# A change to a kernel

A Trainium2 kernel in raw Bass. Each change is traced through the code before it is run; then its result is given, and at the end why.

## The inputs

From the reference program:

~~~python
D_MODEL = 1024
BATCH = 1
SEQ = 1024
DEPTH = 1
ML_H = 4
ML_HD = D_MODEL // 8
ML_W = ML_H * ML_HD
ML_CONV = 4
ML_CHUNK = 64
ATT_H = 8
ATT_KV = 2
ATT_HD = 64
ATT_W = ATT_H * ATT_HD
WINDOW = 128
ATT_BLOCK = WINDOW
ROPE_THETA = 10000.0
MIX_W = ML_W + ATT_W
IN_COLS = 4 * ML_W + 2 * ML_H + ATT_W + 2 * ATT_KV * ATT_HD
D_FF = 2816
FFN_CONV = 3
N_MOD = 6
RMS_EPS = 1e-6
HEAD_DIM = 64
N_Q_HEADS = 8
N_KV_HEADS = 2
Q_PER_KV = N_Q_HEADS // N_KV_HEADS
ATTN_WIDTH = N_Q_HEADS * HEAD_DIM
KV_WIDTH = N_KV_HEADS * HEAD_DIM
ROPE_PAIRS = HEAD_DIM // 4
Q_BLOCK = 128
POOL_WINDOWS = (2, 4, 8, 16)
N_POOL_GROUPS = len(POOL_WINDOWS)
POOL_WIDTH = D_MODEL - ATTN_WIDTH
POOL_GROUP_DIM = POOL_WIDTH // N_POOL_GROUPS
MIX_WIDTH = ATTN_WIDTH + POOL_WIDTH
IN_WIDTH = ATTN_WIDTH + 2 * KV_WIDTH + POOL_WIDTH
D_FF_2 = ((8 * D_MODEL // 3 + 255) // 256) * 256
GRID_W = 64
EPS = 1e-6
_drawn_inputs = setup_inputs
def setup_inputs(seed=0):
    out = dict(first_inputs(seed))
    for name, value in second_inputs(seed + 1).items():
        if name != "x":
            out[name + "_2"] = value
    return out
def setup_inputs(seed=0):
    import zlib
    import numpy as np
    out = dict(_drawn_inputs(seed))
    spreads = {}
    factors = {'pre_mix_g': 3.751,
     'ml_conv_b': 8.0,
     'ml_i_b': 200.0,
     'ml_norm_g': 7.46,
     'attn_sinks': 8.0,
     'attn_norm_g': 4.042,
     'post_mix_g': 3.787,
     'pre_ffn_g': 2.773,
     'ffn_conv_b': 6.994,
     'post_ffn_g': 3.962,
     'norm1_g_2': 2.774,
     'q_norm_g_2': 8.0,
     'k_norm_g_2': 8.0,
     'pool_b_2': 6.442,
     'pool_scale_2': 3.127,
     'norm2_g_2': 7.709}
    for name, (base, spread) in spreads.items():
        noise = np.random.default_rng([zlib.crc32(name.encode()), seed]).standard_normal(out[name].shape)
        drawn = base * np.exp(spread * noise) if base else spread * noise
        out[name] = __import__('jax').numpy.asarray(drawn.astype(out[name].dtype))
    for name, factor in factors.items():
        out[name] = (out[name] * factor).astype(out[name].dtype)
    return out
~~~

## The kernel

This version passes the check below. Parts that the changes do not touch are left out, as marked.

~~~python
import math
from contextlib import ExitStack
import concourse.bass as bass
from concourse import mybir
F32 = mybir.dt.float32
F32R = mybir.dt.float32r
ALU = mybir.AluOpType
ACT = mybir.ActivationFunctionType
AX = mybir.AxisListType
P = 128
D = 1024
T = 1024
DK = D // P
NB = T // P
HALF = 512
FF = 2816
FT = FF // P
ML_H = 4
# ... lines 19 to 30 left out
N_FF = 3 * FT
# ... lines 32 to 49 left out
    def __init__(self, off, i=None, per=0):
        self.off, self.i, self.per = off, i, per
    def __add__(self, k):
        return At(self.off + k, self.i, self.per)
    def val(self, mul=1, add=0):
        return self.off * mul + add if self.i is None else self.i * (self.per * mul) + (self.off * mul + add)
# ... lines 56 to 68 left out
    def __init__(self, eng, sem, start):
        self.eng, self.sem, self.n, self.box = eng, sem, start[0], start
# ... lines 71 to 74 left out
    def wait(self, back=0):
# ... lines 76 to 80 left out
def block_kernel(nc, a, out):
    ctx = ExitStack()
    with ctx:
        def sb(name, shape, dt=F32):
            return ctx.enter_context(nc.sbuf_tensor(name, shape, dt))
        sems, cleared = {}, []
        def sem(name):
            if name not in sems:
                sems[name] = cleared.pop() if cleared else ctx.enter_context(nc.semaphore(name))
            return sems[name]
# ... lines 91 to 94 left out
                def _(pool):
                    for n in old:
                        pool.sem_clear(sems[n])
# ... lines 98 to 101 left out
        identF = sb("identF", [P, P])
        onesF = sb("onesF", [P, P])
# ... lines 104 to 107 left out
        selF = sb("selF", [ML_H, ML_H, P])
        small = sb("small", [P, 64])
        identR = sb("identR", [P, P], F32R)
        bandR = sb("bandR", [P, 2, 2 * P], F32R)
        gateR = sb("gateR", [P, 2, DK, 64], F32R)
# ... lines 113 to 118 stand in the diff
        gateF = sb("gateF", [P, DK, 64])
        FREE_KB = 71
        ATT_KB = 6
        with nc.sbuf_tensor("arena_lead", [P, (FREE_KB - 32 - ATT_KB) * 256], F32), \
             nc.sbuf_tensor("query_operand", [P, ATT_KB * 256], F32R) as att_r, \
             nc.sbuf_tensor("hid_hi", [P, 4, T], F32R) as hidhi, \
             nc.sbuf_tensor("hid_lo", [P, 4, T], F32R) as hidlo:
            pass
        arena = sb("arena", [P, FREE_KB * 256])
        def ar(kb, *shape):
            n = 1
            for s in shape:
                n *= s
            v = arena[:, kb * 256:kb * 256 + n]
            if len(shape) == 2:
                return v.rearrange("p (a b) -> p a b", b=shape[1])
            return v
        ps = [ctx.enter_context(nc.psum_tensor(f"ps{i}", [P, T], F32)) for i in range(4)]
        up, down = ps[0:2], ps[2:4]
        x_park = nc.dram_tensor("x_park", (P, DK, T), F32, kind="Internal").ap()
        spill = nc.dram_tensor("spill", (P, 10, T), F32, kind="Internal").ap()
# ... lines 140 to 279 left out
                    def _(pool):
                        pool_prog(pool)
            n_up[0] += n
        def par_col(name, j=0, n=1):
            return par[:, PAR[name] + j:PAR[name] + j + n]
# ... lines 285 to 318 left out
        gbias, eps, sinks_in, csig = small[:, 18:19], small[:, 19:20], small[:, 24:32], small[:, 32:40]
# ... lines 320 to 324 left out
        squares, x_sums = ar(32, DK, T), up[0][:, :]
# ... lines 326 to 478 left out
        LN_EXP, EXP = "natural_log_exp_and_others", "exp_and_others"
# ... lines 480 to 493 left out
            def sp(self, sp):
                if self.park:
                    if self.y is not None:
                        sp.wait_ge(self.x_sum, DK)
                    sp.dma_start(x_park, self.src).then_inc(self.parked, 16)
            def act_rstd(self, act, r):
                nc.scalar.activation(self.rstd[r], self.sums[r], ACT.Ln, bias=eps, scale=1.0 / D).then_inc(self.log_done, 1)
                act.wait_ge(self.log_done, r + 1)
                nc.scalar.activation(self.rstd[r], self.rstd[r], ACT.Exp, scale=-0.5).then_inc(self.rstd_done, 1)
# ... lines 503 to 524 left out
            def pe(self, pe):
                if self.rounds == 2:
                    for k in range(DK):
                        pe.wait_ge(self.sq_done, k + 1)
                        sum_squares(self.sums[1], cbuf[:, k % 2, :], k == 0, k == DK - 1).then_inc(self.sum_done, 1)
# ... lines 530 to 568 left out
        qk, vt = ar(0, DK, T), ar(32, ML_H, T)
        hml = qk[:, 0:ML_H, :]
# ... lines 571 to 575 left out
        late_rows = (6 - ADA_FIRST) * DK
# ... lines 577 to 585 stand in the diff
        tables_in, raw_copied, rotated, rope_step = (sem("rope1_" + x) for x in ("tables", "copied", "rotated", "steps"))
        gate_sum, gate_row, rows_stored = sem("gate_sum"), sem("gate_rows"), sem("gate_rows_stored")
        g_dve, g_act, g_pe = sem("gates_vector"), sem("gates_scalar"), sem("gates_turned")
        gates_out = down[1]
# ... lines 590 to 592 left out
        def chunks(row):
            return row.rearrange("h (c t) -> h c t", t=P)
# ... lines 595 to 600 left out
        with nc.Block("w_in") as block:
# ... lines 602 to 616 left out
            def _(pe):
# ... lines 618 to 636 left out
                for t in range(2, N_IN):
                    pe.wait_ge(up_free, t + 1)
                    product(pe, up[t % 2], At(t))
# ... lines 640 to 651 stand in the diff
                        if seg:
                            pe.wait_ge(late_done, seg)
                        reduce_ada(down[1], seg * DK, late_acc[seg % 2]).then_inc(late_reduced, 1)
            @block.scalar
            def _(act):
# ... lines 657 to 659 left out
                for t in range(N_IN):
# ... lines 661 to 664 left out
                    if kind == "qkv":
                        if t >= 4:
                            act.wait_ge(spilled[t % 4], 16)
                        nc.scalar.activation(c, acc, ACT.Copy).then_inc(up_free, 1)
                        act.wait_ge(up_free, t + 3)
                        act.sem_inc(raw_copied, 1)
                    elif kind == "conv":
                        if t < 10:
                            act.wait_ge(spilled[t % 4], 32 if t >= 8 else 16)
                        nc.scalar.activation(c, acc, ACT.Identity, scale=conv_w(t - 6, 3),
                                             bias=par_col("ml_conv_b", t - 6)).then_inc(tap, 1)
                        act.wait_ge(up_free, t + 3)
# ... lines 677 to 683 stand in the diff
                        act.wait_ge(conv, 8)
                        nc.scalar.activation(c, acc, ACT.Sigmoid).then_inc(up_free, 1)
# ... lines 686 to 691 left out
                    if t == 2:
                        act.wait_ge(g_dve, 4)
# ... lines 694 to 702 left out
            def _(dve):
# ... lines 704 to 747 left out
                for t in range(N_IN):
# ... lines 749 to 758 left out
                    if kind_of(t) == "conv":
                        acc, c = up[t % 2], cbuf[:, t % 4, :]
                        dve.wait_ge(tap, t - 5)
                        for d in (1, 2, 3):
                            if d > 1:
                                dve.wait_ge(conv_step, 2 * (t - 6) + d - 1)
                            nc.vector.scalar_tensor_tensor(out=c[:, d:T], in0=acc[:, 0:T - d], scalar=conv_w(t - 6, 3 - d),
                                                           in1=c[:, d:T], op0=ALU.mult, op1=ALU.add)\
                              .then_inc(up_free if d == 3 else conv_step, 1)
# ... lines 768 to 775 stand in the diff
                        if k:
# ... lines 777 to 780 left out
                    for seg in late_closed(t - 2):
                        dve.wait_ge(late_reduced, seg + 1)
                        modulate(ADA_FIRST + seg, down[1][:, seg * DK:(seg + 1) * DK]).then_inc(late_done, 1)
# ... lines 784 to 788 left out
            def _(pool):
                for t, to in ((0, 8), (1, 9), (2, 4), (3, 5), (4, 6), (5, 7)):
                    if t == 1:
                        pool.wait_ge(raw_copied, 2)
# ... lines 793 to 841 stand in the diff
                    act.wait_ge(c_turned, c + 1)
                    if c >= 2:
# ... lines 844 to 871 stand in the diff
                    if c:
                        pe.wait_ge(c_tokens, c)
                        pe.wait_ge(c_weights, c)
                    for h in range(ML_H):
                        nc.tensor.transpose(ps_k[:, h, :], qk[:, 4 + h, tok(c)], identF[:, :])
                        nc.tensor.transpose(ps_v[:, h, :], vt[:, h, tok(c)], identF[:, :])
                        mm = nc.tensor.matmul(ps_s[:, h, :], qk[:, 4 + h, tok(c)], qk[:, h, tok(c)], start=True, stop=True)
# ... lines 879 to 968 stand in the diff
            t_sq, t_ss, t_log, t_rstd, t_nrm = (sem(name + x) for x in ("_sq", "_ss", "_log", "_rstd", "_normed"))
            t_kvq = sem(name + "_kvq")
            with nc.Block(name) as block:
                @block.sync
                def _(sp):
                    sp.dma_start(cos_t, a["rope"][:, 2 * table, :]).then_inc(t_in, 16)
                    sp.dma_start(sin_t, a["rope"][:, 2 * table + 1, :]).then_inc(t_in, 16)
                    if reload:
                        sp.dma_start(kvq, spill[:, 4:10, :]).then_inc(t_kvq, 16)
# ... lines 978 to 1028 left out
                def _(dve):
                    dve.wait_ge(t_in, 32)
                    for j in range(5):
                        if head_norm:
                            rstd = cbuf[:, 2 + j % 2, :]
                            dve.wait_ge(t_rstd, j + 1)
                            nc.vector.scalar_tensor_tensor(out=kvq[:, j, :], in0=kvq[:, j, :],
                                                           scalar=qg if j < 4 else kg, in1=rstd,
                                                           op0=ALU.mult, op1=ALU.mult).then_inc(t_nrm, 1)
# ... lines 1038 to 1040 left out
                        nc.vector.tensor_tensor(cbuf[:, j % 2, :], down[j % 2][:, :], sin_t, ALU.mult).then_inc(t_sin, 1)
                        nc.vector.tensor_tensor(kvq[:, j, :], kvq[:, j, :], cos_t, ALU.mult).then_inc(t_acc, 1)
                        dve.wait_ge(t_sin, j + 1)
                        dve.wait_ge(t_acc, 2 * j + 1)
                        nc.vector.tensor_tensor(kvq[:, j, :], kvq[:, j, :], cbuf[:, j % 2, :], ALU.add).then_inc(t_acc, 1)
# ... lines 1046 to 1086 stand in the diff
            ptile = ML_H * P
            vblocks = NB + pad // P
# ... lines 1089 to 1109 left out
            S = {x: sem(f"{name}_{x}") for x in (
                "keys", "vturned", "vhi", "vlo", "q_hi", "q_split", "scores", "stat", "neg_max", "exp", "sum", "recip",
                "scaled", "turned", "p_hi", "p_lo", "pv", "out_copy", "out", "band")}
# ... lines 1113 to 1119 stand in the diff
                                                 ACT.Copy).then_inc(S["keys"], 1)
                    for c in range(NB):
                        act.wait_ge(S["vturned"], c + 1)
                        nc.scalar.activation(vall[:, c + pad // P, :, 64:128],
                                             up[c % 2][:, 0:P].rearrange("p (g d) -> p g d", g=2),
                                             ACT.Copy).then_inc(S["vhi"], 1)
# ... lines 1126 to 1144 left out
                def _(pe):
                    for c in range(NB):
                        if c >= 2:
                            pe.wait_ge(S["vlo"], c - 1)
                        nc.tensor.transpose(up[c % 2][:, 0:P], va[:, c * P:(c + 1) * P],
                                            identF[:, :]).then_inc(S["vturned"], 1)
# ... lines 1151 to 1168 left out
            def tokens(n):
                return bass.ds(n.val(P), P)
# ... lines 1171 to 1189 left out
            def gr_closed(n, e):
                if not full:
                    return gr_before(n, e)
                return group_under(n, e) if closes(e) else None
# ... lines 1194 to 1203 stand in the diff
                        tok, q = tokens(n), qsts[n.off % 2]
                        ge(act, S["scores"], unit(n, 0), -per_n)
# ... lines 1206 to 1208 left out
                        nc.scalar.activation(qhi_odd[64:128, :, :], qa[64:128, :, tok], ACT.Copy).then_inc(S["q_hi"], 1)
                    def exponentials(n, e):
# ... lines 1211 to 1217 left out
                        else:
                            for r in range(4):
                                nc.scalar.activation(prob[sl][:, r * wk:(r + 1) * wk], up[sl][:, r * wk:(r + 1) * wk],
                                                     ACT.Exp, scale=SC, bias=st[:, sl, 4 + r:5 + r],
                                                     accum_out=st[:, sl, 8 + r:9 + r])
                            nc.scalar.activation(st[:, sl, 12:16], st[:, sl, 12:16], ACT.Exp).then_inc(S["exp"], 1)
# ... lines 1224 to 1226 left out
                    def body(n, more):
                        for e in range(per_n):
                            if e == 0 and more:
# ... lines 1230 to 1237 stand in the diff
                            for h in range(2):
                                act.wait_ge(S["turned"], u.val(2, h + 1))
                                nc.scalar.activation(half_of(pths[(e // units) % 2], e, h), half_src(h),
# ... lines 1241 to 1252 stand in the diff
                        nc.scalar.activation(otmp[0:64, :], ps_o[side(gr)][64:128, :], ACT.Copy).then_inc(S["out_copy"], 1)
                    query_blocks(act, ahead, body)
                @block.gpsimd
                def _(pool):
                    def band(n):
                        ge(pool, S["pv"], At(2 * n.off, n.i, 2 * n.per), -2)
# ... lines 1259 to 1266 stand in the diff
                        for e in range(per_n):
                            u, sl = unit(n, e), e % 2
                            pool.wait_ge(S["recip"], u.val(add=1))
                            q = 1 if full else 4
                            p = prob[sl].rearrange("p (r k) -> p r k", k=T // q)
                            nc.gpsimd.tensor_tensor(p, p, st[:, sl, 16:16 + q].unsqueeze(2).to_broadcast([P, q, T // q]),
# ... lines 1273 to 1282 stand in the diff
                    def scores(n, e, first=False):
# ... lines 1284 to 1288 left out
                        acc, q = up[e % 2], qsts[n.off % 2]
# ... lines 1290 to 1341 left out
                    def body(n, more):
                        for e in range(per_n):
# ... lines 1344 to 1346 left out
                            if group_under(n, e) is not None:
                                if full:
                                    part = e % units
                                    values(group_under(n, e), 1 - e // units, unit(n, e) + (-1),
# ... lines 1351 to 1360 stand in the diff
                @block.vector
                def _(dve):
# ... lines 1363 to 1404 left out
                    def outputs(n, gr, g):
                        dve.wait_ge(S["out_copy"], gr.val(add=1))
                        for half in range(2):
                            o_ = ps_o[side(gr)][0:64, :].rearrange("p (j s t) -> p j s t", s=2, t=P)[:, :, half, :]
                            t_ = otmp[0:64, :].rearrange("p (j s t) -> p j s t", s=2, t=P)[:, :, half, :]
                            ins = nc.vector.tensor_tensor(qa[64 * half:64 * half + 64, 2 * g:2 * g + 2, tokens(n)],
                                                          o_, t_, ALU.add)
                        ins.then_inc(S["out"], 1)
# ... lines 1413 to 1417 left out
                    def body(n, more):
                        for e in range(per_n):
# ... lines 1420 to 1427 left out
                            if gr is not None and full:
                                outputs(n if e >= units else n + (-1), gr, 1 - e // units)
                            elif gr is not None:
                                outputs(n if e else n + (-1), gr, ((e - 1) // units) % 2)
# ... lines 1432 to 1438 stand in the diff
        class Mix:
            def __init__(self):
                self.squared, self.summed, self.log_done, self.rstd_done = (
                    sem("mix_" + x) for x in ("squares", "sums", "logs", "rstd"))
                self.product = sem("mix_products")
                self.op_hi, self.op_lo = sem("mix_hi"), sem("mix_lo")
            def tile(self, j):
                return hml[:, j, :] if j < 4 else qa[:, j - 4, :]
            def sp(self, sp):
                pass
# ... lines 1449 to 1465 left out
            def pe(self, pe):
                for j in range(4):
                    pe.wait_ge(self.squared, j + 1)
                    sum_squares(down[1], cbuf[:, j, :], j == 0, j == 3).then_inc(self.summed, 1)
# ... lines 1470 to 1517 left out
        def feed_forward(name, base, y, conv_gelu, lead, x_again=None, y_squares=None):
            u0 = n_up[0]
            F = {x: sem(f"{name}_{x}") for x in ("tap", "step", "conv", "act", "prod", "phi", "plo", "dsum", "dfree", "zero")}
# ... lines 1521 to 1673 left out
                            dve.sem_inc(F["prod"], 1)
# ... lines 1675 to 1679 left out
                            nc.vector.tensor_tensor(cb(p, 1), cb(p, 1), cb(p, 0), ALU.mult).then_inc(F["prod"], 1)
# ... lines 1681 to 1730 left out
                    def _(pool):
                        add_squares(pool, y_squares[0], y_squares[1])
# ... lines 1733 to 1748 left out
            def __init__(self):
                self.loaded, self.given, self.step, self.mean = (
                    sem("pool_" + x) for x in ("in", "given", "steps", "means"))
                self.product, self.biased = sem("pool_out"), sem("pool_bias")
            def sp(self, sp):
                sp.dma_start(edge_t, a["edge"]).then_inc(self.loaded, 16)
                sp.dma_start(pool_wt, a["pool_w_2"][0].rearrange("g c d -> c g d")).then_inc(self.loaded, 16)
# ... lines 1756 to 1816 left out
            def __init__(self):
                self.op_hi, self.op_lo = sem("mix2_hi"), sem("mix2_lo")
            def tile(self, j):
                return qa[:, j, :] if j < 4 else pool_u[:, j - 4, :]
            def sp(self, sp):
                pass
            def pe(self, pe):
                pass
# ... lines 1825 to 1853 left out
        o_turn, o_copy, o_out = sem("out_turned"), sem("out_copied"), sem("out_stored")
# ... lines 1855 to 1858 left out
            def _(pe):
                for b in range(NB):
                    if b >= 2:
                        pe.wait_ge(o_copy, b - 1)
                    for k in range(DK):
                        mm = nc.tensor.transpose(up[b % 2][:, k * P:(k + 1) * P], xt[:, k, b * P:(b + 1) * P], identF[:, :])
                    mm.then_inc(o_turn, 1)
            @block.scalar
            def _(act):
                for b in range(NB):
                    act.wait_ge(o_turn, b + 1)
                    nc.scalar.activation(rows[:, b, :], up[b % 2][:, :], ACT.Copy).then_inc(o_copy, 1)
            @block.sync
            def _(sp):
                for b in range(NB):
                    sp.wait_ge(o_copy, b + 1)
                    sp.dma_start(out_v[b], rows[:, b, :]).then_inc(o_out, 16)
                sp.wait_ge(o_out, 16 * NB)
# ... lines 1877 to 1888 left out
    row = ((t // 64).astype(f)[None, :] * inv[:, None]).astype(f)
    col = ((t % 64).astype(f)[None, :] * inv[:, None]).astype(f)
    two = _np.tile(_np.concatenate([row, row, col, col]), (2, 1))
# ... lines 1892 to 1912 left out
~~~

## The check

Each version is built for the chip and then run in the instruction-level simulator with its race detector on. The run must end, and the outputs must be finite and agree with the reference within bounds. A version can fail by a data race, a semaphore race, a deadlock, NaN or inf, wrong values, a read of memory that it has not written, or a refusal by the build. The simulator fills memory that was never written with NaN and refuses most reads of bytes that still belong to an earlier tile.

## Change 1, to the kernel above

~~~diff
--- before.py
+++ after.py
@@ -113,6 +113,8 @@
         raw = sb("raw", [P, RAW, D])
         whi = sb("whi", [P, RING, D], F32R)
         wlo = sb("wlo", [P, RING, D], F32R)
+        with nc.sbuf_tensor("chunk_work", [P, DK * T], F32) as chunk_work:
+            pass
         hhi = sb("hhi", [P, DK, T], F32R)
         hlo = sb("hlo", [P, DK, T], F32R)
         cbuf = sb("cbuf", [P, 4, T])
@@ -577,9 +579,11 @@
         LATE_FROM = 8
         row_z, row_i, row_a, row_w, row_m, row_c = (
             arena[0:ML_H, kb * 256:kb * 256 + T] for kb in (32, 36, 40, 44, 60, 64))
-        cols = sb("key_columns", [P, 2, NB, ML_H])
+        col_space = gateF[:, :, :].rearrange("p a b -> p (a b)")
+        cols = col_space[:, 0:P].rearrange("p (a c h) -> p a c h", a=4, h=ML_H)
+        decay = col_space[:, P:P + ML_H * NB].rearrange("p (h c) -> p h c", c=NB)
         m0 = small[0:ML_H, 44:52]
-        rows_dram = nc.dram_tensor("gate_rows", (3, ML_H, T), F32, kind="Internal").ap()
+        rows_dram = nc.dram_tensor("gate_rows", (ML_H, T), F32, kind="Internal").ap()
         KEY_SCALE = math.log(float(P) ** -0.5)
         tap, conv, conv_step = sem("ml_tap"), sem("ml_conv"), sem("ml_conv_step")
         spilled = [sem(f"spilled{i}") for i in range(4)]
@@ -640,12 +644,15 @@
                     if 2 <= t <= 6:
                         rotate(t - 2)
                     if t == 6:
-                        pe.wait_ge(g_act, 4)
-                        for i, row in enumerate((row_i, row_z)):
+                        pe.wait_ge(g_act, 5)
+                        for i, row in enumerate((row_i, row_z, row_w, row_m)):
                             for c in range(NB):
                                 at = (i * NB + c) * ML_H
-                                mm = nc.tensor.transpose(gates_out[:, at:at + ML_H], row[:, c * P:(c + 1) * P],
-                                                         identF[0:ML_H, 0:ML_H])
+                                nc.tensor.transpose(gates_out[:, at:at + ML_H], row[:, c * P:(c + 1) * P],
+                                                    identF[0:ML_H, 0:ML_H])
+                        for h in range(ML_H):
+                            mm = nc.tensor.matmul(gates_out[:, P + h * NB:P + (h + 1) * NB], selF[:, h, :],
+                                                  chunks(row_w)[:, :, P - 1], start=True, stop=True)
                         mm.then_inc(g_pe, 1)
                     for seg in late_closed(t - 1):
                         pe.wait_ge(late_added, (seg + 1) * DK)
@@ -677,7 +684,7 @@
                         nc.scalar.activation(qk[:, t - 6, :], c, ACT.Silu).then_inc(conv, 1)
                     elif kind == "v":
                         if t == 14:
-                            act.wait_ge(rows_stored, 48)
+                            act.wait_ge(rows_stored, 16)
                             act.wait_ge(g_pe, 1)
                         nc.scalar.activation(vt[:, t - 14, :], acc, ACT.Copy).then_inc(up_free, 1)
                     else:
@@ -768,8 +775,9 @@
                     if t == 7:
                         dve.wait_ge(g_pe, 1)
                         nc.vector.tensor_copy(cols[:, :, :, :].rearrange("p a c h -> p (a c h)"),
-                                              gates_out[:, 0:2 * NB * ML_H]).then_inc(g_dve, 1)
-                        dve.wait_ge(rows_stored, 48)
+                                              gates_out[:, 0:P])
+                        nc.vector.tensor_copy(decay[:, :, :].rearrange("p h c -> p (h c)"),
+                                              gates_out[:, P:P + ML_H * NB]).then_inc(g_dve, 1)
                     for m in late_at(t):
                         k, seg = m % DK, m // DK
                         dve.wait_ge(late_loaded[m % 3], 16 * (m // 3 + 1))
@@ -793,49 +801,83 @@
                     else:
                         pool.wait_ge(rope_step, 3 * ROPED.index(t) + 3)
                     pool.dma_start(spill[:, to, :], cbuf[:, t % 4, :]).then_inc(spilled[t % 4], 16)
-                pool.wait_ge(g_act, 5)
-                for r, row in enumerate((row_a, row_w, row_m)):
-                    pool.dma_start(rows_dram[r], row).then_inc(rows_stored, 16)
+                pool.wait_ge(g_dve, 8)
+                pool.dma_start(rows_dram, row_a).then_inc(rows_stored, 16)
                 for t in range(18, N_IN):
                     pool.wait_ge(up_free, t + 3)
                     pool.dma_start(spill[:, t - 18, :], cbuf[:, t % 4, :]).then_inc(spilled[t % 4], 16)
-                pool.wait_ge(rows_stored, 48)
+                pool.wait_ge(rows_stored, 16)
                 for i in range(4):
                     pool.wait_ge(spilled[i], 16 * (3 if i < 2 else 2))
         n_up[0] += N_IN
         def heads(v, width=P):
             return v.rearrange("p (h t) -> p h t", t=width)
-        queries, weights_, key_tok, value_tok, value_w, bc_a, bc_w, bc_m = ([None, None] for _ in range(8))
-        for i in range(2):
-            queries[i], weights_[i] = heads(cbuf[:, i, 0:512]), heads(cbuf[:, i, 512:1024])
-            key_tok[i] = heads(cbuf[:, 2, 512 * i:512 * i + 512])
-            value_w[i] = heads(ar(48 + 4 * i, 1024), 2 * P)
-            bc_a[i], bc_w[i], bc_m[i] = (heads(ar(56 + 6 * i + 2 * r, 512)) for r in range(3))
-        value_tok = [heads(ar(68, 512)), heads(gateF[:, :, :].rearrange("p a b -> p (a b)"))]
-        state = heads(cbuf[:, 3, :], 2 * P)
-        ps_num, ps_den, ps_s = heads(up[0][:, 0:512]), up[1][:, 0:512], heads(up[1][:, 512:1024])
-        ps_k, ps_v, ps_u = heads(down[0][:, 0:512]), heads(down[0][:, 512:1024]), down[1]
+        VA = P + 1
+        work_at = [0]
+        def work(*shape):
+            n, at = math.prod(shape), work_at[0]
+            work_at[0] += n
+            v = chunk_work[:, at:at + n]
+            return v.rearrange("p (a b) -> p a b", b=shape[1]) if len(shape) == 2 else v
+        weights_, key_tok, gate_tok = ([work(ML_H, P) for _ in range(2)] for _ in range(3))
+        value_tok, value_w, numer = ([work(ML_H, VA) for _ in range(2)] for _ in range(3))
+        state, squares_c = work(ML_H, VA), work(ML_H, P)
+        stats = [[work(ML_H) for _ in range(6)] for _ in range(2)]
+        row_bc = ar(48, ML_H, T)
+        ps_heads = [up[h // 2][:, (h % 2) * HALF:(h % 2) * HALF + 3 * VA].rearrange("p (a b) -> p a b", b=VA)
+                    for h in range(ML_H)]
+        ps_k, ps_v = heads(down[0][:, 0:512]), heads(down[0][:, 512:1024])
+        ps_s, ps_t = heads(down[1][:, 0:512]), heads(down[1][:, 512:1024])
         qa = ar(16, 4, T)
         ka, va = ar(32, T), ar(36, T)
         kvq = ar(16, 6, T)
-        rows_in = [sem("chunk_rows0"), sem("chunk_rows1")]
-        c_turned, c_tokens, c_arg, c_exp, c_query, c_weights, c_ones = (
-            sem("chunk_" + x) for x in ("turned", "tokens", "exponents", "exps", "queries", "weights", "decays"))
-        c_main, c_update, c_read, c_den, c_den_free, c_state, c_zero, c_done, kvq_in = (
-            sem("chunk_" + x) for x in ("outputs", "update", "read", "den", "den_free", "state", "zero", "done", "kvq"))
+        rows_in = [sem(f"chunk_rows{i}") for i in range(NB // 2)]
+        gate_in, kvq_in = [sem("chunk_gates0"), sem("chunk_gates1")], sem("chunk_kvq")
+        c_turned, c_tokens, c_arg, c_exp, c_weights, c_values, c_gain = (
+            sem("chunk_" + x) for x in ("turned", "tokens", "exponents", "exps", "weights", "values", "gains"))
+        c_main, c_update, c_out = (sem("chunk_" + x) for x in ("outputs", "update", "out_turned"))
+        c_state, c_zero, c_num, c_den, c_sq, c_var, c_log, c_rstd, c_scaled, c_done = (
+            sem("chunk_" + x) for x in ("state", "zero", "numerators", "den", "squares", "var", "logs", "rstd", "scaled",
+                                        "done"))
         with nc.Block("ml_chunks") as block:
             def tok(c):
                 return slice(c * P, (c + 1) * P)
             @block.sync
             def _(sp):
-                for c in range(NB):
-                    if c >= 2:
-                        sp.wait_ge(c_done, c - 1)
-                    for r, v in enumerate((bc_a, bc_w, bc_m)):
-                        sp.dma_start(v[c % 2], rows_dram[r][:, tok(c)].partition_broadcast(P)).then_inc(rows_in[c % 2], 16)
+                for c in range(0, NB, 2):
+                    two = slice(c * P, (c + 2) * P)
+                    sp.dma_start(row_bc[:, :, two], rows_dram[:, two].partition_broadcast(P)).then_inc(rows_in[c // 2], 16)
+                    if c == 0:
+                        for b in range(2):
+                            sp.dma_start(gate_tok[b], spill[:, 0:4, tok(b)]).then_inc(gate_in[b], 16)
+                for c in range(2, NB):
+                    sp.wait_ge(c_done, c - 1)
+                    sp.dma_start(gate_tok[c % 2], spill[:, 0:4, tok(c)]).then_inc(gate_in[c % 2], 16)
                 sp.wait_ge(c_turned, NB)
                 sp.dma_start(kvq, spill[:, 4:10, :]).then_inc(kvq_in, 16)
                 sp.wait_ge(kvq_in, 16)
+            @block.gpsimd
+            def _(pool):
+                def values(c):
+                    pool.wait_ge(c_tokens, c + 1)
+                    if c >= 2:
+                        pool.wait_ge(c_update, c - 1)
+                    nc.gpsimd.tensor_tensor(value_w[c % 2], value_tok[c % 2],
+                                            cols[:, 1, c, :].unsqueeze(2).to_broadcast([P, ML_H, VA]),
+                                            ALU.mult).then_inc(c_values, 1)
+                def gains_of(c):
+                    pool.wait_ge(gate_in[c % 2], 16 * (c // 2 + 1))
+                    nc.gpsimd.tensor_tensor(gate_tok[c % 2], gate_tok[c % 2],
+                                            par_col("ml_norm_g", 0, 4).unsqueeze(2).to_broadcast([P, ML_H, P]),
+                                            ALU.mult).then_inc(c_gain, 1)
+                nc.gpsimd.memset(value_tok[0][:, :, P:VA], 1.0)
+                nc.gpsimd.memset(value_tok[1][:, :, P:VA], 1.0).then_inc(c_zero, 1)
+                pool.wait_ge(c_zero, 2)
+                values(0)
+                gains_of(0)
+                for c in range(1, NB):
+                    values(c)
+                    gains_of(c)
             @block.scalar
             def _(act):
                 def tokens(c):
@@ -844,28 +886,36 @@
                         act.wait_ge(c_update, c - 1)
                         act.wait_ge(c_main, c - 1)
                     nc.scalar.activation(key_tok[c % 2], ps_k, ACT.Copy)
-                    nc.scalar.activation(value_tok[c % 2], ps_v, ACT.Copy)
-                    for h in range(ML_H):
-                        ins = nc.scalar.activation(value_w[c % 2][:, h, 0:P], ps_v[:, h, :], ACT.Identity,
-                                                   scale=cols[:, 1, c, h:h + 1])
-                    ins.then_inc(c_tokens, 1)
+                    nc.scalar.activation(value_tok[c % 2][:, :, 0:P], ps_v, ACT.Copy).then_inc(c_tokens, 1)
                 def exponentials(c):
                     act.wait_ge(c_arg, c + 1)
                     w = weights_[c % 2]
                     for h in range(ML_H):
                         ins = nc.scalar.activation(w[:, h, :], w[:, h, :], ACT.Exp, bias=cols[:, 0, c, h:h + 1])
                     ins.then_inc(c_exp, 1)
+                def squares_of(c):
+                    act.wait_ge(c_num, c + 1)
+                    for h in range(ML_H):
+                        ins = nc.scalar.activation(squares_c[:, h, :], numer[c % 2][:, h, 0:P], ACT.Square,
+                                                   accum_out=stats[c % 2][1][:, h:h + 1])
+                    ins.then_inc(c_sq, 1)
+                def rstd(c):
+                    v = stats[c % 2][2]
+                    act.wait_ge(c_var, 2 * c + 2)
+                    nc.scalar.activation(v, v, ACT.Ln, bias=eps, scale=1.0 / P).then_inc(c_log, 1)
+                    act.wait_ge(c_log, c + 1)
+                    nc.scalar.activation(v, v, ACT.Exp, scale=-0.5).then_inc(c_rstd, 1)
                 nc.scalar.preload_act_table_set(LN_EXP)
+                tokens(0)
                 exponentials(0)
-                tokens(0)
                 tokens(1)
                 for c in range(NB):
                     if c + 1 < NB:
                         exponentials(c + 1)
-                    act.wait_ge(c_main, c + 1)
-                    nc.scalar.activation(hml[:, :, tok(c)], ps_num, ACT.Copy).then_inc(c_read, 1)
+                    squares_of(c)
                     if c + 2 < NB:
                         tokens(c + 2)
+                    rstd(c)
             @block.tensor
             def _(pe):
                 def turn(c):
@@ -879,90 +929,130 @@
                     mm.then_inc(c_turned, 1)
                 def update(c):
                     pe.wait_ge(c_tokens, c + 1)
-                    pe.wait_ge(c_ones, c + 1)
+                    pe.wait_ge(c_values, c + 1)
+                    if c:
+                        pe.wait_ge(c_num, c)
+                    for h in range(ML_H):
+                        mm = nc.tensor.matmul(ps_heads[h][:, 2, :], key_tok[c % 2][:, h, :], value_w[c % 2][:, h, :],
+                                              start=True, stop=True)
+                    mm.then_inc(c_update, 1)
+                def outputs(c):
                     if c:
                         pe.wait_ge(c_state, c)
+                        pe.wait_ge(c_num, c)
+                    else:
+                        pe.wait_ge(c_zero, 2)
                     for h in range(ML_H):
-                        mm = nc.tensor.matmul(ps_u[:, h * 256:h * 256 + 256], key_tok[c % 2][:, h, :],
-                                              value_w[c % 2][:, h, :], start=True, stop=True)
-                    mm.then_inc(c_update, 1)
-                def outputs(c):
+                        nc.tensor.matmul(ps_heads[h][:, 1, :], qk[:, h, tok(c)], state[:, h, :], start=True, stop=True)
                     pe.wait_ge(c_weights, c + 1)
-                    pe.wait_ge(c_query, c + 1)
                     pe.wait_ge(c_tokens, c + 1)
+                    for h in range(ML_H):
+                        mm = nc.tensor.matmul(ps_heads[h][:, 0, :], weights_[c % 2][:, h, :], value_tok[c % 2][:, h, :],
+                                              start=True, stop=True)
+                    mm.then_inc(c_main, 1)
+                def turn_back(c):
+                    pe.wait_ge(c_scaled, c + 1)
                     if c:
-                        pe.wait_ge(c_read, c)
-                        pe.wait_ge(c_den_free, c)
-                        pe.wait_ge(c_state, c)
-                    else:
-                        pe.wait_ge(c_zero, 1)
-                    w, q = weights_[c % 2], queries[c % 2]
+                        pe.wait_ge(c_done, c)
                     for h in range(ML_H):
-                        nc.tensor.matmul(ps_num[:, h, :], value_tok[c % 2][:, h, :], w[:, h, :], start=True, stop=False)
-                        nc.tensor.matmul(ps_num[:, h, :], state[:, h, 0:P], q[:, h, :], start=False, stop=True)
-                    nc.tensor.matmul(ps_den, onesF[:, :], w.rearrange("p h t -> p (h t)"), start=True, stop=False,
-                                     skip_group_check=True)
-                    for h in range(ML_H):
-                        mm = nc.tensor.matmul(heads(ps_den)[:, h, :], state[:, h, P:2 * P], q[:, h, :], start=False,
-                                              stop=(h == ML_H - 1), skip_group_check=True)
-                    mm.then_inc(c_main, 1)
+                        mm = nc.tensor.transpose(ps_t[:, h, :], numer[c % 2][:, h, 0:P], identF[:, :])
+                    mm.then_inc(c_out, 1)
                 turn(0)
+                turn(1)
                 update(0)
-                turn(1)
                 for c in range(NB):
                     outputs(c)
                     if c + 2 < NB:
                         turn(c + 2)
                     if c + 1 < NB:
                         update(c + 1)
+                    if c:
+                        turn_back(c - 1)
+                turn_back(NB - 1)
             @block.vector
             def _(dve):
                 def exponents(c):
-                    dve.wait_ge(rows_in[c % 2], 48 * (c // 2 + 1))
+                    dve.wait_ge(rows_in[c // 2], 16)
                     if c >= 2:
                         dve.wait_ge(c_main, c - 1)
-                    nc.vector.tensor_tensor(weights_[c % 2], bc_a[c % 2],
+                    nc.vector.tensor_tensor(weights_[c % 2], row_bc[:, :, tok(c)],
                                             causal[:, :].unsqueeze(1).to_broadcast([P, ML_H, P]), ALU.add).then_inc(c_arg, 1)
-                    nc.vector.tensor_tensor(queries[c % 2], qk[:, 0:4, tok(c)], bc_w[c % 2], ALU.mult).then_inc(c_query, 1)
-                    if c >= 2:
-                        dve.wait_ge(c_update, c - 1)
-                    nc.vector.tensor_copy(value_w[c % 2][:, :, P:2 * P],
-                                          cols[:, 1, c, :].unsqueeze(2).to_broadcast([P, ML_H, P])).then_inc(c_ones, 1)
                 def weigh(c):
                     dve.wait_ge(c_exp, c + 1)
                     dve.wait_ge(c_turned, c + 1)
                     nc.vector.tensor_tensor(weights_[c % 2], weights_[c % 2], ps_s, ALU.mult).then_inc(c_weights, 1)
-                nc.vector.memset(cbuf[:, 3, :], 0.0).then_inc(c_zero, 1)
-                exponents(0)
-                exponents(1)
-                weigh(0)
-                dve.wait_ge(c_zero, 1)
-                for c in range(NB):
-                    if c + 1 < NB:
-                        weigh(c + 1)
-                    w, m = bc_w[c % 2], bc_m[c % 2]
-                    m_flat = m.rearrange("p h t -> p (h t)")
+                def new_state(c):
                     dve.wait_ge(c_update, c + 1)
                     dve.wait_ge(c_main, c + 1)
                     if c:
                         dve.wait_ge(c_state, c)
                     for h in range(ML_H):
                         ins = nc.vector.scalar_tensor_tensor(out=state[:, h, :], in0=state[:, h, :],
-                                                             scalar=w[:, h, P - 1:P],
-                                                             in1=ps_u[:, h * 256:h * 256 + 256], op0=ALU.mult,
-                                                             op1=ALU.add)
+                                                             scalar=decay[:, h, c:c + 1], in1=ps_heads[h][:, 2, :],
+                                                             op0=ALU.mult, op1=ALU.add)
                     ins.then_inc(c_state, 1)
-                    nc.vector.tensor_tensor(m_flat, ps_den, m_flat, ALU.max).then_inc(c_den, 1)
-                    dve.wait_ge(c_den, 3 * c + 1)
-                    nc.vector.scalar_tensor_tensor(out=m_flat, in0=ps_den, scalar=-1.0, in1=m_flat, op0=ALU.mult,
-                                                   op1=ALU.max).then_inc(c_den_free, 1)
-                    dve.wait_ge(c_den_free, c + 1)
-                    nc.vector.reciprocal(m_flat, m_flat).then_inc(c_den, 2)
-                    dve.wait_ge(c_den, 3 * c + 3)
-                    dve.wait_ge(c_read, c + 1)
-                    nc.vector.tensor_tensor(hml[:, :, tok(c)], hml[:, :, tok(c)], m, ALU.mult).then_inc(c_done, 1)
+                def numerators(c):
+                    n = numer[c % 2]
+                    dve.wait_ge(c_main, c + 1)
+                    if c >= 2:
+                        dve.wait_ge(c_out, c - 1)
+                    for i in range(2):
+                        nc.vector.tensor_copy(n[:, 2 * i:2 * i + 2, :],
+                                              up[i].rearrange("p (a b) -> p a b", b=HALF)[:, :, 0:VA]).then_inc(c_den, 1)
+                    for h in range(ML_H):
+                        dve.wait_ge(c_den, 5 * c + h // 2 + 1)
+                        ins = nc.vector.scalar_tensor_tensor(out=n[:, h, :], in0=ps_heads[h][:, 1, :],
+                                                             scalar=cols[:, 2, c, h:h + 1], in1=n[:, h, :],
+                                                             op0=ALU.mult, op1=ALU.add)
+                    ins.then_inc(c_num, 1)
+                def denominators(c):
+                    n, r = numer[c % 2], stats[c % 2][0]
+                    d = n[:, :, P]
+                    dve.wait_ge(c_num, c + 1)
+                    nc.vector.scalar_tensor_tensor(out=r, in0=d, scalar=-1.0, in1=d, op0=ALU.mult,
+                                                   op1=ALU.max).then_inc(c_den, 1)
+                    dve.wait_ge(c_den, 5 * c + 3)
+                    nc.vector.tensor_tensor(r, r, cols[:, 3, c, :], ALU.max).then_inc(c_den, 1)
+                    dve.wait_ge(c_den, 5 * c + 4)
+                    nc.vector.reciprocal(r, r).then_inc(c_den, 1)
+                def variance(c):
+                    r, q, v = stats[c % 2][0:3]
+                    dve.wait_ge(c_den, 5 * c + 5)
+                    dve.wait_ge(c_sq, c + 1)
+                    nc.vector.tensor_tensor(v, q, r, ALU.mult).then_inc(c_var, 1)
+                    dve.wait_ge(c_var, 2 * c + 1)
+                    nc.vector.tensor_tensor(v, v, r, ALU.mult).then_inc(c_var, 1)
+                def scale(c):
+                    n, r, v = numer[c % 2][:, :, 0:P], stats[c % 2][0], stats[c % 2][2]
+                    dve.wait_ge(c_rstd, c + 1)
+                    nc.vector.tensor_tensor(v, v, r, ALU.mult).then_inc(c_scaled_by, 1)
+                    dve.wait_ge(c_scaled_by, c + 1)
+                    nc.vector.tensor_tensor(n, n, v.unsqueeze(2).to_broadcast([P, ML_H, P]), ALU.mult)\
+                      .then_inc(c_scaled, 1)
+                def gated(c):
+                    dve.wait_ge(c_out, c + 1)
+                    dve.wait_ge(c_gain, c + 1)
+                    nc.vector.tensor_tensor(hml[:, :, tok(c)], ps_t, gate_tok[c % 2], ALU.mult).then_inc(c_done, 1)
+                c_scaled_by = sem("chunk_scale")
+                nc.vector.memset(state, 0.0).then_inc(c_zero, 1)
+                exponents(0)
+                exponents(1)
+                weigh(0)
+                for c in range(NB):
+                    if c + 1 < NB:
+                        weigh(c + 1)
+                    new_state(c)
+                    numerators(c)
+                    denominators(c)
+                    if c:
+                        scale(c - 1)
                     if c + 2 < NB:
                         exponents(c + 2)
+                    variance(c)
+                    if c:
+                        gated(c - 1)
+                scale(NB - 1)
+                gated(NB - 1)
         cos_t, sin_t = ar(40, T), ar(44, T)
         def rope_stage(name, table, rot, reload, head_norm, also=None):
             t_in, t_rot, t_sin, t_acc = sem(name + "_in"), sem(name + "_rotated"), sem(name + "_sin"), sem(name + "_sum")
@@ -1046,41 +1136,7 @@
         gflat = gateR[:, :, :, :].rearrange("p i a b -> p (i a b)")
         qhi_odd = att_r[:, 1024:1536].rearrange("p (j t) -> p j t", t=P)
         hflat, lflat = hhi[:, :, :].rearrange("p k t -> p (k t)"), hlo[:, :, :].rearrange("p k t -> p (k t)")
-        class Heads:
-            def __init__(self):
-                self.gates_in, self.squared, self.summed, self.log_done, self.rstd_done, self.normed, self.gated = (
-                    sem("heads_" + x) for x in ("gates_in", "squares", "sums", "logs", "rstd", "normed", "gated"))
-                self.turn = sem("heads_turn")
-                self.gates = ar(48, ML_H, T)
-                self.sq, self.rstd = heads(cbuf[:, 3, 0:512]), heads(cbuf[:, 3, 512:1024])
-                self.acc = down[1][:, 512:1024]
-            def tok(self, n):
-                return bass.ds(n.val(P), P)
-            def sp(self, sp):
-                sp.dma_start(self.gates, spill[:, 0:4, :]).then_inc(self.gates_in, 16)
-            def act_square(self, act, n):
-                nc.scalar.activation(self.sq, hml[:, :, self.tok(n)], ACT.Square).then_inc(self.squared, 1)
-            def act_rstd(self, act, n):
-                act.wait_ge(self.summed, n.val(add=1))
-                if n.off > 0 or n.i is not None:
-                    act.wait_ge(self.gated, n.val())
-                nc.scalar.activation(self.rstd, heads(self.acc), ACT.Ln, bias=eps, scale=1.0 / P).then_inc(self.log_done, 1)
-                act.wait_ge(self.log_done, n.val(add=1))
-                nc.scalar.activation(self.rstd, self.rstd, ACT.Exp, scale=-0.5).then_inc(self.rstd_done, 1)
-            def pe(self, pe, n):
-                pe.wait_ge(self.squared, n.val(add=1))
-                nc.tensor.matmul(self.acc, onesF[:, :], cbuf[:, 3, 0:512], start=True, stop=True).then_inc(self.summed, 1)
-            def pool(self, pool, n):
-                h, gate = hml[:, :, self.tok(n)], self.gates[:, :, self.tok(n)]
-                gain = par_col("ml_norm_g", 0, 4).unsqueeze(2).to_broadcast([P, ML_H, P])
-                nc.gpsimd.tensor_tensor(gate, gate, gain, ALU.mult)
-                pool.wait_ge(self.rstd_done, n.val(add=1))
-                pool.sem_inc(self.turn, 1)
-                nc.gpsimd.tensor_tensor(h, h, self.rstd, ALU.mult).then_inc(self.normed, 1)
-                pool.wait_ge(self.normed, n.val(add=1))
-                pool.sem_inc(self.turn, 1)
-                nc.gpsimd.tensor_tensor(h, h, gate, ALU.mult).then_inc(self.gated, 1)
-        def attention(name, full, also=None):
+        def attention(name, full):
             pad = 0 if full else P
             nkc = NB if full else 2
             wk = nkc * P
@@ -1113,7 +1169,7 @@
             with nc.Block(name + "_keys") as block:
                 @block.scalar
                 def _(act):
-                    nc.scalar.preload_act_table_set(LN_EXP if also else EXP)
+                    nc.scalar.preload_act_table_set(EXP if full else LN_EXP)
                     for g in range(2):
                         for r in range(2):
                             nc.scalar.activation(khh[64 * r:64 * r + 64, g, pad:kn], ka[64 * g:64 * g + 64, :],
@@ -1194,10 +1250,6 @@
             def side(gr):
                 return (gr.off % 2) if full else 0
             with nc.Block(name) as block:
-                if also:
-                    @block.sync
-                    def _(sp):
-                        also.sp(sp)
                 @block.scalar
                 def _(act):
                     def stage_queries(n):
@@ -1230,8 +1282,6 @@
                                 stage_queries(n + 1)
                             if e + 1 < per_n or more:
                                 exponentials(n, e + 1)
-                            if also and e == 1 and (n.off > 0 or n.i is not None):
-                                also.act_rstd(act, n + (-1))
                             u, gr = unit(n, e), group(n, e)
                             if e % units == 0:
                                 ge(act, S["pv"], gr, -1)
@@ -1241,12 +1291,8 @@
                                                      ACT.Copy).then_inc(S["p_hi"], 1)
                             if gr_closed(n, e) is not None:
                                 copy_out(gr_closed(n, e))
-                        if also:
-                            also.act_square(act, n)
                         if not more:
                             copy_out(group(n, per_n - 1))
-                            if also:
-                                also.act_rstd(act, n)
                     def copy_out(gr):
                         act.wait_ge(S["pv"], gr.val(add=1))
                         ge(act, S["out"], gr)
@@ -1259,8 +1305,6 @@
                         nc.gpsimd.tensor_copy(vband[n.off % 2],
                                               lflat[:, bass.ds(n.val(384), 768)]).then_inc(S["band"], 1)
                     def ahead():
-                        if also:
-                            pool.wait_ge(also.gates_in, 16)
                         if not full:
                             band(At(0))
                     def body(n, more):
@@ -1273,10 +1317,6 @@
                                                     ALU.mult).then_inc(S["scaled"], 1)
                         if not full and more:
                             band(n + 1)
-                        if also and (n.off > 0 or n.i is not None):
-                            also.pool(pool, n + (-1))
-                        if also and not more:
-                            also.pool(pool, n)
                     query_blocks(pool, ahead, body)
                 @block.tensor
                 def _(pe):
@@ -1351,10 +1391,6 @@
                                            range(2 * part, 2 * part + 2))
                                 else:
                                     values(gr_before(n, e), ((e - 1) // units) % 2, unit(n, e) + (-1))
-                            if also and e == 0 and (n.off > 0 or n.i is not None):
-                                also.pe(pe, n + (-1))
-                        if also and not more:
-                            also.pe(pe, n)
                         if not more:
                             values(group(n, per_n - 1), 1, unit(n, per_n - 1))
                     query_blocks(pe, ahead, body)
@@ -1432,7 +1468,7 @@
                         if not more:
                             outputs(n, group(n, per_n - 1), 1)
                     query_blocks(dve, ahead, body)
-        attention("attn", False, Heads())
+        attention("attn", False)
         lasting = ("weights_loaded0", "weights_loaded1", "weights_hi", "weights_lo", "tiles_multiplied", "up_free",
                    "dve_step", "spilled0", "spilled1", "spilled2", "spilled3", "gate_rows_stored")
         recycle("clear_mixers", lasting)
~~~

### Trace

1. Hunks in order.
 - `chunk_work`: 8192 floats, opened and closed before `hhi`.
 - `cols` and `decay` move into `gateF`; `rows_dram` shrinks to one row set.
 - w_in PE at t=6: four rows turned, four `selF` matmuls, wait `g_act` 5.
 - w_in ACT, DVE and pool: `rows_stored` 48 becomes 16, a second copy for `decay`, pool waits `g_dve` 8.
 - ml_chunks: new buffers, PSUM map and semaphores; four programs rewritten and a pool program added, with the head norm folded in.
 - `Heads` and every `also` hook leave attention.

2. Space. `work` hands out weights/key/gate 6×512=3072, value_tok/value_w/numer 6×516=3096, state 516, squares 512, stats 12×4=48: 7244 of 8192 floats. `chunk_work` is 32 KiB, exactly the bytes `hhi` takes next. In ml_chunks nothing printed touches `hhi`; attention writes it in a later block. `row_bc` is KB 48..64, clear of `vt` (32..48) and `kvq` (16..40).

3. Gate columns. Index `(i*NB+c)*ML_H` matches "p (a c h)": a=0 row_i, 1 row_z, 2 row_w, 3 row_m, 128 columns. `decay` is columns 128..159, `(h c)`, filled by a [4,128] by [4,8] matmul at `chunks(row_w)[:, :, P - 1]`. All lie in one bank of `down[1]`; each write stands alone, so clearing the bits hurts nothing. The selector fill of `selF` is in left-out lines; its shape fits one row per head.

4. Are the rows ready, and is their space freed? The old pool read rows a, w and m after `g_act` 5, so PE at 5 sees w and m. `row_a` goes out after `g_dve` 8; the t=7 increment count is unchanged, and its earlier counts are left out. The DVE lost its wait on stored rows, but the finished `row_m` (KB 60) is now read only by PE, and DVE waits `g_pe` 1. `row_a` (KB 40) is overwritten only by `vt`, and ACT waits 16 at t=14. Early readers of `gateF` stand in left-out lines; the gate product must precede these rows.

5. PSUM. Each head has a bank: 3×129=387 of 512 floats, slot 0 intra, 1 inter, 2 update. Can PE write while DVE reads? `update(c)` waits `c_num` c, and `outputs(c)` waits `c_state` c and `c_num` c. `new_state(c)` and `numerators(c)` wait `c_main` c+1, and update(c) is earlier on PE; the Trainium skill's TensorE page states that matmuls complete in program order. `new_state(c)` precedes numerators(c) on the strict FIFO of VectorE, so `c_num` c+1 covers slot 2. `ps_s` and `ps_t` are different banks of `down[1]`; `turn_back(c)` waits `c_done` c. turn(c) waits `c_tokens` c and `c_weights` c, covering ps_k, ps_v and ps_s.

6. Start. DVE: memset state, exponents 0 and 1, weigh(0). ACT: tokens(0), exponentials(0), tokens(1). PE: turn(0), turn(1) after `c_tokens` 1 and `c_weights` 1, update(0), outputs(0) after `c_zero` 2. Two engines raise `c_zero`, but its total is 2, so 2 needs both. new_state(0) has no wait on the memset; `c_main` 1 implies `c_zero` 2. The ones column is written by pool memsets before values(0), behind `c_zero` 2.

7. Middle trip c=3. DVE weigh(4) needs exponentials(4), whose argument came in trip 2. new_state and numerators need outputs(3), and `c_out` 2 from turn_back(1), issued in PE trip 2 after scale(1). scale(2) needs rstd(2), in ACT trip 2 after tokens(4), which needs turn(4). That turn needs tokens(3) and weigh(3), both earlier. variance(3) needs squares_of(3), behind exponentials(4). gated(2) needs turn_back(2), behind turn(5) and update(4), whose values(4) follows gains_of(3). That gate load waits `c_done` 2 from gated(1), trip 2. No cycle.

8. Last trip c=7: no weigh, turn or update; scale(6), variance(7), gated(6), then PE turn_back(7) waits `c_scaled` 8 from scale(7). `c_done` reaches 8. Sync issues the last gate load at `c_done` 6, then kvq at `c_turned` 8, when keys and values have been read.

9. Counts. `c_den` rises 5 per trip: copies 5c+1 and 5c+2, absolute 5c+3, max 5c+4, reciprocal 5c+5; `h // 2` picks the right copy. `c_var` takes two, `c_scaled_by` one. Each dependent DVE pair has a wait, which the Trainium skill's VectorE page demands despite the DRAIN.

10. Reuse. tokens(c) overwrites `value_tok` after `c_update` c-1, which implies values(c-2). `value_w` has the same wait on pool. numerators(c) overwrites `numer` after `c_out` c-1, whose chain passes c_scaled, c_rstd and the squares. gate_tok reload waits gated(c-2). stats q: ACT waits `c_num` c+1, after variance(c-2) on DVE. weights_: exponents(c) waits `c_main` c-1. hml writes tok(c-1), whose query readers finished with `c_main`.

11. Arithmetic. Weights are [key, query], so lhsT gives query tokens by 129; qᵀ·state also; column 128 is the denominator. r = 1/max(|d|, m). Sum of squares times r² over 128 plus eps, to -0.5, times r, gives normalised heads. The turn back puts dimensions on partitions, matching `gate_tok` and `ml_norm_g`. Did an unmasked infinity enter the PE transpose? row_m's formula is left out, and the same values passed earlier.

12. Legality. GpSimd touches only SBUF; DVE takes one PSUM tensor each time; the copy spans two banks by pattern. `up[i].rearrange` acts on a handle where other lines slice first; nothing printed shows a refusal. Square ran under LN_EXP in the old Heads. Attention keeps its table choice, and no surviving wait names a removed semaphore.

13. Weighing. No printed line gives a fault. Riskiest is PE's update(c+1) over slot 2 of the banks that DVE reads, closed by `pe.wait_ge(c_num, c)`. Residual doubt lies in the unseen `g_dve` count, early readers of `gateF`, and the handle call. The forecast is a pass.

Verdict before the run: it passes the check (chance of passing: 77 in 100).

### Result

The version passed the check. It also gave the right result on a Trainium2 chip.

## Why change 1 passed

A near version failed with a data race:

~~~text
PsumBankConflict: PSUM bank conflict (core 0): DVE READ(ps0) and the earlier PE WRITE(ps0) both use PSUM bank 0, partitions 0-31, and nothing orders them: the earlier instruction is PE instruction #1314 and engine DVE is only synchronized with PE instructions through #1313.
Prior Instruction I-2612 :  PE Matmult wait:S[chunk_tokens]>=1 out=[dt.float32@ps0_set:[[1024, 128], [1, 129]]] in=[dt.float32@chunk_work_set+3072:[[8192, 128], [1, 129]], dt.float32@chunk_work_set:[[8192, 128], [1, 128]]] start_tensor_calc=True stop_tensor_calc=True tile_size=(128, 128) tile_position=(0, 0) 
[cut]
~~~

From that version to this one (the hunks that bear on the fault; 3 others are left out):

~~~diff
--- before.py
+++ after.py
@@ -932,5 +932,5 @@
                     pe.wait_ge(c_values, c + 1)
                     if c:
-                        pe.wait_ge(c_state, c)
+                        pe.wait_ge(c_num, c)
                     for h in range(ML_H):
                         mm = nc.tensor.matmul(ps_heads[h][:, 2, :], key_tok[c % 2][:, h, :], value_w[c % 2][:, h, :],
@@ -944,6 +944,5 @@
                         pe.wait_ge(c_zero, 2)
                     for h in range(ML_H):
-                        mm = nc.tensor.matmul(ps_heads[h][:, 1, :], qk[:, h, tok(c)], state[:, h, :], start=True, stop=True)
-                    mm.then_inc(c_inter, 1)
+                        nc.tensor.matmul(ps_heads[h][:, 1, :], qk[:, h, tok(c)], state[:, h, :], start=True, stop=True)
                     pe.wait_ge(c_weights, c + 1)
                     pe.wait_ge(c_tokens, c + 1)
@@ -985,5 +984,5 @@
                 def new_state(c):
                     dve.wait_ge(c_update, c + 1)
-                    dve.wait_ge(c_inter, c + 1)
+                    dve.wait_ge(c_main, c + 1)
                     if c:
                         dve.wait_ge(c_state, c)
~~~

Each head has its own PSUM bank: `ps_heads[h]` holds slot 0 (weights times values), slot 1 (queries times state) and slot 2 (the update). Disjoint columns do not protect these accesses. The PSUM skill page gives the rule: two engines must be ordered by bank × quadrant.

`new_state` reads only slot 2, so waiting for the update and the query matmuls looks sufficient. `outputs(c)`, however, still has to write slot 0 of the same banks. The printed `dve.wait_ge(c_main, c + 1)` covers both groups, because `c_main` rises on the last slot 0 matmul.

The near version waited for `c_inter`, raised after the slot 1 matmuls. Its message names PE #1314, a 129-column write to `ps0` from `chunk_work` at 3072 and 0. Those are `value_tok[0]` and `weights_[0]`, so this is head 0's slot 0 matmul in `outputs(0)`. DVE was ordered only through #1313, likely the last slot 1 matmul. The DVE read is not named but is likely `new_state(0)`.

In the other direction, `pe.wait_ge(c_num, c)` in `update` keeps the next slot 2 writes behind the reads of slots 0 and 1 in `numerators`. The near version had `c_state` there. That second overlap was not reported and is not run by itself.

The trace in hindsight. The forecast was right. Step 5 decided it: it mapped one bank per head, then quoted `c_main` for the DVE reads and `c_num` for the next update. Step 13 chose the `c_num` side as riskiest; the near run reported the `c_main` side, which step 5 had also closed. The recounts hold: 7244 floats of 8192, 387 columns of 512, five `c_den` increments per trip, and value_tok at float 3072 as in the message. Steps 3, 4 and 11 rested on left-out lines: the fill of `selF`, the earlier `g_dve` counts and `gateF` readers, and the formula of row_m, which had not gone through the PE transpose before. The pass settles these for this input, and also step 12's doubt about `up[i].rearrange`.

To carry over. When several matmul results share a PSUM bank and a wait is tied to only some of them, check every PE write to that bank against each DVE read, in both directions, even where the columns are disjoint.
